# A change to a kernel

A Trainium2 kernel in Tile. Each change is traced through the code before it is run; then its result is given, and at the end why.

## The inputs

From the reference program:

~~~python
D_MODEL = 1024
BATCH = 1
SEQ = 512
DEPTH = 4
DEC_BATCH = 8
DEC_SEQ = 4
PAST_LEN = 4096
PAGE_SIZE = 128
N_MIXERS = 4
N_POOL_L = (DEPTH + 3) // 4
N_CONV_L = (DEPTH + 2) // 4
N_GM_L = (DEPTH + 1) // 4
N_SC_L = DEPTH // 4
POOL_WINDOWS = (2, 4, 8, 16)
N_POOL_GROUPS = len(POOL_WINDOWS)
POOL_GROUP = D_MODEL // N_POOL_GROUPS
POOL_BUF = max(POOL_WINDOWS) - 1
CONV_WIDTH = 31
D_CONV = D_MODEL
CONV_BUF = CONV_WIDTH - 1
CHUNK = 128
D_GM = D_MODEL
N_GM_GROUPS = 4
GM_GROUP = D_GM // N_GM_GROUPS
SC_WIDTH = 3
SC_BUF = SC_WIDTH - 1
D_FF = -(-8 * D_MODEL // (3 * 256)) * 256
EPS = 1e-6
kernel_name = 'hybrid_pool_conv_gmlp_shortconv_decode_step'
_drawn_inputs = setup_inputs
def setup_inputs(seed: int = 0) -> dict:
    key = jax.random.key(seed)
    ks = iter(jax.random.split(key, 40))
    f32 = jnp.float32
    def nrm(shape, scale):
        return jax.random.normal(next(ks), shape, f32) * scale
    def gain(shape):
        return 1.0 + nrm(shape, 0.1)
    D = D_MODEL
    return {
        'x_prompt': nrm((BATCH, SEQ, D), 1.0),
        'x_sample': nrm((DEC_BATCH, DEC_SEQ, D), 1.0),
        'state_pool': nrm((N_POOL_L, DEC_BATCH, POOL_BUF, D), 1.0),
        'state_conv': nrm((N_CONV_L, DEC_BATCH, CONV_BUF, D_CONV), 0.5),
        'state_shortconv': nrm((N_SC_L, DEC_BATCH, SC_BUF, D), 1.0),
        'norm_mix': gain((DEPTH, D)),
        'norm_ffn': gain((DEPTH, D)),
        'norm_final': gain((D,)),
        'pool_w': nrm((N_POOL_L, N_POOL_GROUPS, POOL_GROUP, POOL_GROUP), POOL_GROUP ** -0.5),
        'pool_scale': gain((N_POOL_L, D)),
        'conv_w_in': nrm((N_CONV_L, D, 2 * D_CONV), D ** -0.5),
        'conv_b_in': nrm((N_CONV_L, 2 * D_CONV), 0.02),
        'conv_dw': nrm((N_CONV_L, CONV_WIDTH, D_CONV), CONV_WIDTH ** -0.5),
        'conv_dw_b': nrm((N_CONV_L, D_CONV), 0.02),
        'conv_ln_g': gain((N_CONV_L, D_CONV)),
        'conv_ln_b': nrm((N_CONV_L, D_CONV), 0.02),
        'conv_w_out': nrm((N_CONV_L, D_CONV, D), D_CONV ** -0.5),
        'gm_w_in': nrm((N_GM_L, D, 2 * D_GM), D ** -0.5),
        'gm_ln_g': gain((N_GM_L, D_GM)),
        'gm_ln_b': nrm((N_GM_L, D_GM), 0.02),
        'gm_w_s': nrm((N_GM_L, N_GM_GROUPS, CHUNK, CHUNK), CHUNK ** -0.5),
        'gm_b_s': gain((N_GM_L, N_GM_GROUPS, CHUNK)),
        'gm_w_out': nrm((N_GM_L, D_GM, D), D_GM ** -0.5),
        'sc_w_in': nrm((N_SC_L, D, 3 * D), D ** -0.5),
        'sc_conv': nrm((N_SC_L, SC_WIDTH, D), SC_WIDTH ** -0.5),
        'sc_w_out': nrm((N_SC_L, D, D), D ** -0.5),
        'ffn_w_in': nrm((DEPTH, D, 2 * D_FF), D ** -0.5),
        'ffn_w_out': nrm((DEPTH, D_FF, D), D_FF ** -0.5),
    }
def setup_inputs(seed=0):
    import zlib
    import numpy as np
    out = dict(_drawn_inputs(seed))
    spreads = {}
    factors = {'conv_b_in': 2.752, 'conv_ln_b': 4.567, 'gm_ln_b': 2.86}
    for name, (base, spread) in spreads.items():
        noise = np.random.default_rng([zlib.crc32(name.encode()), seed]).standard_normal(out[name].shape)
        drawn = base * np.exp(spread * noise) if base else spread * noise
        out[name] = __import__('jax').numpy.asarray(drawn.astype(out[name].dtype))
    for name, factor in factors.items():
        out[name] = (out[name] * factor).astype(out[name].dtype)
    return out
~~~

## The kernel

This version passes the check below.

~~~python
from contextlib import ExitStack
import concourse.bass as bass
import concourse.tile as tile
from concourse import mybir
from concourse._compat import with_exitstack
from concourse.masks import make_identity
F32 = mybir.dt.float32
F32R = mybir.dt.float32r
I32 = mybir.dt.int32
AF = mybir.ActivationFunctionType
ALU = mybir.AluOpType
PSUM = bass.MemoryType.PSUM
P = 128
D = 1024
NC = D // P
SEQ = 512
DB, DS = 8, 4
NS = DB * DS
DFF = 2816
NF = DFF // P
HF = NF // 2
DEPTH = 4
EPS = 1e-6
WIN = (2, 4, 8, 16)
PB, CB, SB = 15, 30, 2
CW, SW = 31, 3
CH = 128
NG = 4
HP = SEQ // 2
HW = (HP, HP + NS)
HO = (0, HP)
NT = SEQ + NS
TW = HP + NS
C_MIX = 0
C_FFN = C_MIX + DEPTH * NC
C_FIN = C_FFN + DEPTH * NC
C_PSC = C_FIN + NC
C_CB = C_PSC + NC
C_DW = C_CB + 2 * NC
C_DWB = C_DW + CW * NC
C_LNG = C_DWB + NC
C_LNB = C_LNG + NC
C_SC = C_LNB + NC
N_COL = C_SC + SW * NC
PM = {
    "first": (0, P, P), "same": (512, P, P), "new": (1024, NS, NS),
    "state": (1152, NS, DB * PB), "prev": (1280, 16, P),
}
PM_COLS = 1536
@with_exitstack
def trunk_kernel(
    ctx: ExitStack,
    tc: tile.TileContext,
    xA, xB, xt, xs, g0, pmc, par, st_pool, st_conv, st_sc,
    w_pool, w_cin, w_cout, w_gin, w_gout, w_sin, w_sout, w_fin, w_fout,
    gm_g, gm_b, wsT, wsS, gm_bs,
    o_y, o_pp, o_ps, o_psn, o_cp, o_cs, o_vp, o_vs, o_sp, o_ss,
):
    nc = tc.nc
    A, B = 0, 1
    cp = ctx.enter_context(tc.tile_pool(name="cp", bufs=1))
    ap = ctx.enter_context(tc.tile_pool(name="ap", bufs=NBUF))
    wp = ctx.enter_context(tc.tile_pool(name="wp", bufs=WBUF))
    sp = ctx.enter_context(tc.tile_pool(name="sp", bufs=1))
    pp = ctx.enter_context(tc.tile_pool(name="pp", bufs=8, space=PSUM))
    ctx.enter_context(tc.manual_schedule())
    dve, act, pool = nc.vector, nc.scalar, nc.gpsimd
    def T(name, dt=F32):
        return ap.tile([P, TW], dt, tag="A", name=name)
    def PS(name):
        return pp.tile([P, 512], F32, tag="ps", name=name)
    def b3(v, n=DB):
        return v.rearrange("p (b l) -> p b l", b=n)
    x = [cp.tile([P, NC, HW[h]], F32, tag=f"x{h}", name=f"x{h}") for h in (A, B)]
    colsT = cp.tile([P, N_COL], F32, tag="par", name="colsT")
    cpre = cp.tile([P, NC, CB], F32, tag="cpre", name="cpre")
    ones = cp.tile([P, P], F32, tag="ones", name="ones")
    dve.memset(ones, 1.0)
    def col(i):
        return colsT[:, i : i + 1]
    class Step:
        def __init__(self, loads, mm, evac, flush=False, fill=0.0):
            self.loads, self.mm, self.evac = loads, mm, evac
            self.flush, self.fill = flush, fill
    class Load:
        def __init__(self, src, n, name, share=0):
            self.src, self.n, self.name, self.share = src, n, name, share
            self.raw = self.hi = self.lo = None
        def dma(self):
            self.raw = wp.tile([P, 1024], F32, tag="raw", name=f"raw_{self.name}")[:, : self.n]
            nc.sync.dma_start(self.raw, self.src)
        def split(self):
            n, k = self.n, self.n - self.share
            raw = self.raw
            self.hi = wp.tile([P, 1024], F32R, tag="hi", name=f"hi_{self.name}")[:, :n]
            act.copy(self.hi, raw)
            self.lo = wp.tile([P, 1024], F32R, tag="lo", name=f"lo_{self.name}")[:, :n]
            dve.tensor_sub(self.lo[:, :k], raw[:, :k], self.hi[:, :k].bitcast(F32))
            if self.share:
                pool.tensor_sub(self.lo[:, k:], raw[:, k:], self.hi[:, k:].bitcast(F32))
        def tiles(self):
            for k in range(self.n // P):
                s = slice(k * P, (k + 1) * P)
                yield self.hi[:, s], self.lo[:, s]
    class Stream:
        def __init__(self):
            self.steps, self.loads = [], []
            self.nd = self.ns = 0
            self.pending, self.jobs, self.credit = [], [], 0.0
        def add(self, loads, mm, evac, flush=False, fill=0.0):
            for l in loads:
                if l not in self.loads[-6:]:
                    self.loads.append(l)
            self.steps.append(Step(loads, mm, evac, flush, fill))
        def do(self, fn):
            self.steps.append(fn)
        def job(self, gen):
            self.jobs.append(gen)
        def background(self, budget):
            self.credit = min(self.credit + budget, 2 * budget)
            while self.jobs and self.credit > 0:
                try:
                    v = next(self.jobs[0])
                except StopIteration:
                    self.jobs.pop(0)
                    continue
                if v is None:
                    return
                self.credit -= v
        def drain(self):
            while self.jobs:
                for _ in self.jobs.pop(0):
                    pass
        def advance(self):
            self.pending = [g for g in self.pending if next(g, self) is not self]
        def run(self):
            cur = -1
            for st in self.steps:
                if not isinstance(st, Step):
                    st()
                    continue
                for l in st.loads:
                    cur = max(cur, self.loads.index(l))
                while self.nd < min(cur + 1 + AHEAD, len(self.loads)):
                    self.loads[self.nd].dma()
                    self.nd += 1
                while self.ns < min(cur + 1 + AHEAD, len(self.loads)):
                    self.loads[self.ns].split()
                    self.ns += 1
                while self.nd < min(cur + 1 + AHEAD + WBUF, len(self.loads)):
                    self.loads[self.nd].dma()
                    self.nd += 1
                if st.flush:
                    while self.pending:
                        self.advance()
                ps = st.mm([t for l in st.loads for t in l.tiles()])
                self.advance()
                self.pending.append(st.evac(ps))
                self.background(st.fill)
            while self.pending:
                self.advance()
    S = Stream()
    def mm(wt, acts, halves, name):
        ps = {h: PS(f"ps_{name}_{h}") for h in halves}
        last = len(wt) - 1
        for k, (hi, lo) in enumerate(wt):
            for i, (w, part) in enumerate(((hi, 0), (hi, 1), (lo, 0))):
                for h in halves:
                    nc.tensor.matmul(
                        ps[h][:, : HW[h]],
                        w,
                        acts[h][k][part][:, : HW[h]],
                        start=(k == 0 and i == 0),
                        stop=(k == last and i == 2),
                    )
        return ps
    def rsqrt_(ms, shape_of, mk):
        wi, t = mk("ri"), mk("rt")
        wv, tv = shape_of(wi), shape_of(t)
        dve.tensor_scalar(wv.bitcast(I32), ms.bitcast(I32), 1, None, op0=ALU.logical_shift_right)
        dve.tensor_scalar(wv.bitcast(I32), wv.bitcast(I32), -1, -575186465, op0=ALU.mult, op1=ALU.add)
        for k in (64.0, 16.0, 4.0):
            dve.scalar_tensor_tensor(tv, wv, k, wv, op0=ALU.mult, op1=ALU.mult)
            dve.tensor_mul(tv, tv, ms)
            dve.scalar_tensor_tensor(wv, tv, -3.0, wv, op0=ALU.add, op1=ALU.mult)
        return wi
    def col_rsqrt(acc, h, name):
        w = HW[h]
        ps = PS(f"st_{name}")
        nc.tensor.matmul(ps[:, :w], ones, acc[:, :w], start=True, stop=True)
        ms = T(f"ms_{name}")
        dve.tensor_scalar(ms[:, :w], ps[:, :w], 1.0 / D, EPS, op0=ALU.mult, op1=ALU.add)
        return rsqrt_(ms[:, :w], lambda t: t[:, :w], lambda n: T(f"{n}_{name}"))
    class Norm:
        def __init__(self, gcol, name):
            self.g, self.name = gcol, name
            self.acc = [None, None]
            self.hs = [[None] * NC, [None] * NC]
            self.r = [None, None]
            self.sq = {}
        def square(self, h, c):
            w = HW[h]
            q = self.sq[h, c] = T(f"sq_{self.name}_{h}_{c}")
            act.activation(q[:, :w], x[h][:, c, :], AF.Square)
        def add_square(self, h, c, eng):
            w = HW[h]
            q = self.sq.pop((h, c))
            if c == 0:
                self.acc[h] = q
            else:
                eng.tensor_add(self.acc[h][:, :w], self.acc[h][:, :w], q[:, :w])
        def hi(self, h, c):
            t = T(f"hH_{self.name}_{h}_{c}", F32R)
            act.activation(t[:, : HW[h]], x[h][:, c, :], AF.Identity, scale=col(self.g + c))
            self.hs[h][c] = (t, None)
        def lo(self, h, c):
            w = HW[h]
            hi = self.hs[h][c][0]
            t = T(f"hL_{self.name}_{h}_{c}", F32R)
            dve.scalar_tensor_tensor(
                t[:, :w], x[h][:, c, :], col(self.g + c), hi[:, :w].bitcast(F32),
                op0=ALU.mult, op1=ALU.subtract,
            )
            self.hs[h][c] = (hi, t)
        def finish(self, h):
            if self.r[h] is None:
                self.r[h] = col_rsqrt(self.acc[h], h, f"{self.name}_{h}")
    def feed(n, hcs, eng):
        for h, c in hcs:
            n.hi(h, c)
        for h, c in hcs:
            n.square(h, c)
        yield
        for h, c in hcs:
            n.lo(h, c)
        for h, c in hcs:
            n.add_square(h, c, eng)
    def split(src, w, name):
        hi = T(f"H_{name}", F32R)
        lo = T(f"L_{name}", F32R)
        act.copy(hi[:, :w], src)
        return hi, lo
    def split_lo(parts, src, w, eng):
        hi, lo = parts
        eng.tensor_sub(lo[:, :w], src, hi[:, :w].bitcast(F32))
    def add_x(ps, h, c):
        w = HW[h]
        dve.tensor_add(x[h][:, c, :], ps[:, :w], x[h][:, c, :])
    def cols_of(src, name, share):
        return [Load(src[:, i], 1024, f"{name}_{i}", share) for i in range(2)]
    def ffn(layer, n, nxt, halves=(0, 1), rel=False, fill=(0.0, 0.0), tail=0):
        eng = pool if rel else dve
        hn = "".join(map(str, halves))
        for pi, (j0, j1) in enumerate(((0, HF), (HF, NF))):
            K = j1 - j0
            acts = [[None] * K, [None] * K]
            sil = {}
            def gate_evac(ps, j):
                for h in halves:
                    n.finish(h)
                for h in halves:
                    w = HW[h]
                    t = sil[j, h] = T(f"t_{layer}_{j}_{h}")
                    dve.tensor_mul(t[:, :w], ps[h][:, :w], n.r[h][:, :w])
                    act.activation(t[:, :w], t[:, :w], AF.Silu)
                yield
            def up_evac(ps, j, acts, j0):
                q = {}
                for h in halves:
                    w = HW[h]
                    q[h] = T(f"q_{layer}_{j}_{h}")
                    dve.tensor_mul(q[h][:, :w], ps[h][:, :w], n.r[h][:, :w])
                for h in halves:
                    w = HW[h]
                    t = sil.pop((j, h))
                    eng.tensor_mul(q[h][:, :w], q[h][:, :w], t[:, :w])
                    acts[h][j - j0] = split(q[h][:, :w], w, f"p_{layer}_{j}_{h}")
                yield
                for h in halves:
                    w = HW[h]
                    split_lo(acts[h][j - j0], q[h][:, :w], w, eng)
            for j in range(j0, j1):
                lg, lu = cols_of(w_fin[layer, j], f"fi{layer}_{j}_{hn}", 320 if rel else 0)
                S.add([lg], lambda wt, j=j: mm(wt, n.hs, halves, f"g{layer}_{j}"),
                      lambda ps, j=j: gate_evac(ps, j), flush=(j == j0), fill=fill[0])
                S.add([lu], lambda wt, j=j: mm(wt, n.hs, halves, f"u{layer}_{j}"),
                      lambda ps, j=j, acts=acts, j0=j0: up_evac(ps, j, acts, j0), fill=fill[0])
            def out_evac(ps, m, hs, last):
                for h in hs:
                    add_x(ps[h], h, m)
                if last and layer + 1 < DEPTH:
                    yield from feed(nxt, [(h, m) for h in hs], eng)
                elif last:
                    for h in hs:
                        nxt.square(h, m)
                    yield
                    for h in hs:
                        nxt.add_square(h, m, eng)
                yield
            ks = (j0 + (K + 1) // 2, j1)
            lds = []
            for m in range(NC):
                src = w_fout[layer, m]
                nm = f"fo{layer}_{pi}_{m}_{hn}"
                lds.append([
                    Load(src[:, a * P : b * P], (b - a) * P, f"{nm}_{a}", 192 if rel else 0)
                    for a, b in ((j0, ks[0]), ks)
                ])
            seq = [(m, halves) for m in range(NC)]
            if pi == 1 and tail:
                seq = [(m, halves) for m in range(NC - tail)]
                seq += [(m, (h,)) for h in halves for m in range(NC - tail, NC)]
            for i, (m, hs) in enumerate(seq):
                S.add(lds[m],
                      lambda wt, m=m, hs=hs, acts=acts: mm(wt, acts, hs, f"o{layer}_{pi}_{m}"),
                      lambda ps, m=m, hs=hs, last=(pi == 1): out_evac(ps, m, hs, last),
                      flush=(i == 0), fill=fill[1])
    def out_proj(src, acts, n, name, halves=(0, 1), rel=False, fill=0.0, between=None):
        hn = "".join(map(str, halves))
        eng = pool if rel else dve
        def evac(ps, m):
            for h in halves:
                add_x(ps[h], h, m)
            yield from feed(n, [(h, m) for h in halves], eng)
        for q in range(NC // 2):
            for i, l in enumerate(cols_of(src[q], f"{name}_{q}_{hn}", 320 if rel else 0)):
                m = 2 * q + i
                S.add([l], lambda wt, m=m: mm(wt, acts, halves, f"{name}_{m}"),
                      lambda ps, m=m: evac(ps, m), flush=(m == 0), fill=fill)
                if between:
                    between(m)
    blocks = [(A, 0, P), (A, P, P), (B, 0, P), (B, P, P), (B, HP, NS)]
    consts = cp.tile([P, PM_COLS], F32, tag="consts", name="pm")
    def pm(g, kind):
        o, n, _ = PM[kind]
        return consts[:, o + g * n : o + (g + 1) * n]
    def q4(t):
        return [t[:, 256 * g : 256 * (g + 1)] for g in range(NG)]
    ht = []
    t = wp.tile([P, 1024], F32, tag="hi", name="ht_0")
    nc.sync.dma_start(t, xt[0])
    ht.append(q4(t))
    ht.append([T(f"ht_1_{g}") for g in range(NG)])
    for g in range(NG):
        act.dma_start(ht[1][g][:, :256], q4(xt[1])[g])
    gBt = wp.tile([P, 1024], F32, tag="lo", name="gB")
    nc.sync.dma_start(gBt, g0.partition_broadcast(P)[:, 0, :])
    gB = q4(gBt)
    act.dma_start(consts, pmc)
    wpool = [Load(w_pool[:, i], 1024, f"pool{i}") for i in range(2)]
    for l in wpool:
        l.dma()
    nc.sync.dma_start(x[A], xA)
    act.dma_start(colsT, par)
    for b in (2, 3):
        ht.append([T(f"ht_{b}_{g}") for g in range(NG)])
        for g in range(NG):
            act.dma_start(ht[b][g][:, :256], q4(xt[b])[g])
    ht.append([T(f"ht_4_{g}") for g in range(NG)])
    stt = [T(f"stp_{g}") for g in range(NG)]
    for g in range(NG):
        pool.dma_start(ht[4][g][:NS, :256], q4(xs)[g])
        pool.dma_start(stt[g][: DB * PB, :256], q4(st_pool)[g])
    nf0 = Norm(C_FFN, "f0")
    def pool_half(h):
        w = HW[h]
        bl = [b for b in range(5) if blocks[b][0] == h]
        nb = len(bl)
        mv = sp.tile([P, nb, 2], F32, tag=f"pmv{h}", name=f"pmv{h}")
        dve.memset(mv, 1.0)
        for i, b in enumerate(bl):
            n = blocks[b][2]
            st = sp.tile([P, NG, 6], F32, tag=f"pst{b}", name=f"pst{b}")
            for g in range(NG):
                dve.bn_stats(out=st[:n, g, :], in_=ht[b][g][:n, :256])
            dve.bn_aggr(out=mv[:n, i, :], in_=st[:n])
            yield 1.4
        ms = sp.tile([P, nb], F32, tag=f"pms{h}", name=f"pms{h}")
        dve.tensor_mul(ms, mv[:, :, 0], mv[:, :, 0])
        dve.scalar_tensor_tensor(ms, ms, EPS, mv[:, :, 1], op0=ALU.add, op1=ALU.add)
        rs = rsqrt_(ms, lambda t: t, lambda n: sp.tile([P, nb], F32, tag=f"p{n}{h}", name=f"p{n}{h}"))
        yield 2.5
        for g in range(NG):
            for i, b in enumerate(bl):
                n = blocks[b][2]
                v = ht[b][g][:n, :256]
                dve.scalar_tensor_tensor(
                    v, v, rs[:n, i : i + 1], gB[g][:n, :256], op0=ALU.mult, op1=ALU.mult
                )
                gs = slice(256 * g, 256 * (g + 1))
                if b == 3:
                    nc.sync.dma_start(o_pp[:, gs], v[P - PB :])
                if b == 4:
                    nc.sync.dma_start(o_psn[:, gs], v)
            yield 1.0
        dact = [None] * NC
        def means(c):
            g = c // 2
            pd = PS(f"pd_{h}_{c}")
            mms = []
            for b in bl:
                _, o, n = blocks[b]
                if n == P:
                    mms.append((ht[b], P, o, P, pm(g, "first" if b == 0 else "same"), True))
                    if b > 0:
                        mms.append((ht[b - 1], P, o, 16, pm(g, "prev"), False))
                else:
                    mms.append((ht[b], NS, o, NS, pm(g, "new")[:NS], True))
                    mms.append((stt, DB * PB, o, NS, pm(g, "state")[: DB * PB], False))
            for i, (t, k, o, n, rhs, start) in enumerate(mms):
                nc.tensor.matmul(
                    pd[:, o : o + n], t[g][:k, (c % 2) * P : (c % 2 + 1) * P], rhs,
                    start=start, stop=(i + 1 == len(mms) or mms[i + 1][5]),
                )
            return pd
        def dsplit(c, pd):
            dact[c] = split(pd[:, :w], w, f"d_{h}_{c}")
            split_lo(dact[c], pd[:, :w], w, dve)
        def project(c):
            g = c // 2
            src = wpool[g // 2]
            wt = []
            for k in range(2):
                s = slice((g % 2) * 512 + k * 256 + (c % 2) * P, (g % 2) * 512 + k * 256 + (c % 2 + 1) * P)
                wt.append((src.hi[:, s], src.lo[:, s]))
            return mm(wt, {h: dact[2 * g : 2 * g + 2]}, (h,), f"pw_{c}")[h]
        def residual(c, ps):
            dve.scalar_tensor_tensor(
                x[h][:, c, :], ps[:, :w], col(C_PSC + c), x[h][:, c, :], op0=ALU.mult, op1=ALU.add
            )
            return feed(nf0, [(h, c)], pool)
        pend = []
        for c in range(0, NC, 2):
            pds = [means(c), means(c + 1)]
            yield None
            for i in range(2):
                dsplit(c + i, pds[i])
                yield 0.5
        if h == A:
            for l in wpool:
                l.split()
        prev = None
        for c in range(0, NC, 2):
            pss = [project(c), project(c + 1)]
            yield None
            fs = [residual(c, pss[0]), residual(c + 1, pss[1])]
            for f in fs:
                next(f)
            yield 0.8
            for f in fs:
                next(f, None)
            yield 0.8
    S.do(lambda: [None for _ in pool_half(A)])
    def load_b():
        act.dma_start(x[B], xB)
        act.dma_start(o_ps, st_pool.rearrange("(b l) d -> b l d", b=DB)[:, DS:, :])
        S.job(pool_half(B))
    S.do(load_b)
    n1 = Norm(C_MIX + NC, "n1")
    ffn(0, nf0, n1, (A,), fill=FILL0)
    S.do(S.drain)
    ext = [[None] * NC, [None] * NC]
    cv = [[None] * NC, [None] * NC]
    accm = [None, None]
    cact = [[None] * NC, [None] * NC]
    LS = CB + DS
    def conv_in(h, fill):
        w = HW[h]
        sig, exts = {}, {}
        def gate_evac(ps, c):
            n1.finish(h)
            t = sig[c] = T(f"ct_{h}_{c}")
            dve.tensor_mul(t[:, :w], ps[h][:, :w], n1.r[h][:, :w])
            act.activation(t[:, :w], t[:, :w], AF.Sigmoid, bias=col(C_CB + NC + c))
            yield
        def a_mm(wt, c):
            e = ext[h][c] = T(f"ce_{h}_{c}")
            if h == A:
                pool.memset(e[:, :CB], 0.0)
            else:
                pool.tensor_copy(e[:, :CB], cpre[:, c, :])
                es = exts[c] = T(f"cs_{c}")
                nc.sync.dma_start(es[:, : DB * LS], st_conv[c])
            return mm(wt, n1.hs, (h,), f"ca_{c}")
        def a_evac(ps, c):
            e = ext[h][c]
            q = T(f"cq_{h}_{c}")
            t = sig.pop(c)
            dve.tensor_mul(q[:, :w], ps[h][:, :w], n1.r[h][:, :w])
            ba = col(C_CB + c)
            ev = None
            if h == B:
                ev = b3(exts[c][:, : DB * LS])
                dve.scalar_tensor_tensor(
                    ev[:, :, CB:], b3(q[:, HP:w]), ba, b3(t[:, HP:w]), op0=ALU.add, op1=ALU.mult
                )
            dve.scalar_tensor_tensor(
                e[:, CB : CB + HP], q[:, :HP], ba, t[:, :HP], op0=ALU.add, op1=ALU.mult
            )
            if h == A:
                pool.tensor_copy(cpre[:, c, :], e[:, HP : HP + CB])
            else:
                nc.sync.dma_start(o_cp[:, c, :], e[:, HP : HP + CB])
                nc.sync.dma_start(o_cs[:, c], ev[:, :, DS:])
            S.job(conv_taps(h, c, e, ev))
            if c == NC - 1:
                S.job(conv_norm(h))
            yield
        for c in range(NC):
            la, lg = cols_of(w_cin[c], f"ci{c}_{h}", 320)
            S.add([lg], lambda wt, c=c: mm(wt, n1.hs, (h,), f"cg_{c}"),
                  lambda ps, c=c: gate_evac(ps, c), flush=(c == 0), fill=fill)
            S.add([la], lambda wt, c=c: a_mm(wt, c), lambda ps, c=c: a_evac(ps, c), fill=fill)
    def conv_taps(h, c, e, ev):
        w = HW[h]
        cc = cv[h][c] = T(f"cc_{h}_{c}")
        c2 = T(f"c2_{h}_{c}")
        outs = (cc[:, :HP], c2[:, :HP])
        prs = []
        if ev is not None:
            for t in range(DS):
                pr = T(f"cw_{c}_{t}")
                pv = b3(pr[:, : DB * CW])
                taps = colsT[:, C_DW + c : C_DW + CW * NC : NC].unsqueeze(1).to_broadcast([P, DB, CW])
                pool.tensor_mul(pv, ev[:, :, t : t + CW], taps)
                prs.append(pv)
        for k in range(CW):
            o = outs[k % 2]
            wk = col(C_DW + k * NC + c)
            src = e[:, k : k + HP]
            if k == 0:
                dve.tensor_scalar(o, src, wk, col(C_DWB + c), op0=ALU.mult, op1=ALU.add)
            elif k == 1:
                dve.tensor_scalar(o, src, wk, None, op0=ALU.mult)
            else:
                dve.scalar_tensor_tensor(o, src, wk, o, op0=ALU.mult, op1=ALU.add)
            if k % 2:
                yield 0.8
        if ev is not None:
            for t, pv in enumerate(prs):
                so = b3(cc[:, HP:w])[:, :, t : t + 1]
                dve.tensor_reduce(so, pv, axis=mybir.AxisListType.X, op=ALU.add)
            pool.tensor_scalar(cc[:, HP:w], cc[:, HP:w], col(C_DWB + c), None, op0=ALU.add)
            yield 1.2
        dve.tensor_add(outs[0], outs[0], outs[1])
        if c == 0:
            accm[h] = T(f"cm_{h}")
            act.copy(accm[h][:, :w], cc[:, :w])
        else:
            pool.tensor_add(accm[h][:, :w], accm[h][:, :w], cc[:, :w])
        yield 0.7
    def conv_norm(h):
        w = HW[h]
        yield None
        pm_ = PS(f"cmean_{h}")
        nc.tensor.matmul(pm_[:, :w], ones, accm[h][:, :w], start=True, stop=True)
        yield None
        mu = T(f"cmu_{h}")
        dve.tensor_scalar(mu[:, :w], pm_[:, :w], 1.0 / D, None, op0=ALU.mult)
        av = T(f"cva_{h}")
        sq = []
        for c in range(NC):
            cc = cv[h][c][:, :w]
            dve.tensor_sub(cc, cc, mu[:, :w])
            s = av if c == 0 else T(f"csq_{h}_{c}")
            act.activation(s[:, :w], cc, AF.Square)
            if c:
                pool.tensor_add(av[:, :w], av[:, :w], s[:, :w])
            yield 0.4
        yield None
        yield None
        rs = col_rsqrt(av, h, f"cln_{h}")
        yield 5.0
        for c in range(NC):
            cc = cv[h][c][:, :w]
            dve.tensor_mul(cc, cc, rs[:, :w])
            act.activation(cc, cc, AF.Silu, bias=col(C_LNB + c), scale=col(C_LNG + c))
            cact[h][c] = split(cc, w, f"cn_{h}_{c}")
            yield 0.4
            if c:
                split_lo(cact[h][c - 1], cv[h][c - 1][:, :w], w, dve)
                yield 0.4
        split_lo(cact[h][NC - 1], cv[h][NC - 1][:, :w], w, dve)
    nf1 = Norm(C_FFN + NC, "f1")
    n2 = Norm(C_MIX + 2 * NC, "n2")
    conv_in(A, FILLZ)
    ffn(0, nf0, n1, (B,), rel=True, fill=FILLR)
    S.do(S.drain)
    conv_in(B, FILLZ)
    out_proj(w_cout, cact, nf1, "co", (A,), rel=True, fill=FILLZ)
    ffn(1, nf1, n2, (A,), rel=True, fill=FILLR)
    S.do(S.drain)
    out_proj(w_cout, cact, nf1, "co", (B,))
    ffn(1, nf1, n2, (B,))
    gk = {}
    def gm_consts():
        k = cp.tile([P, PM_COLS], F32, tag="consts", name="gk")
        ws = k[:, :512].rearrange("p (g t) -> p g t", g=NG)
        bs = k[:, 512:1024].rearrange("p (g t) -> p g t", g=NG)
        wss = k[:NS, 1024:1152].rearrange("p (g t) -> p g t", g=NG)
        ident = k[:, 1152:1280]
        make_identity(nc, ident)
        nc.sync.dma_start(ws, wsT)
        nc.sync.dma_start(wss, wsS)
        nc.sync.dma_start(bs, gm_bs.partition_broadcast(P))
        for g in range(NG):
            for w_, n in ((ws, CH), (wss, NS)):
                pool.affine_select(
                    out=w_[:, g, :], in_=w_[:, g, :], pattern=[[1, n]],
                    compare_op=ALU.is_ge, fill=0.0, base=0, channel_multiplier=-1,
                )
        gk.update(ws=ws, bs=bs, wss=wss, ident=ident)
        for nm, src in (("g", gm_g), ("b", gm_b)):
            gk["ln" + nm] = []
            for g in range(NG):
                t = T(f"ln{nm}{g}")
                nc.sync.dma_start(t[:, :256], q4(src)[g].partition_broadcast(P)[:, 0, :])
                gk["ln" + nm].append(t)
    S.do(gm_consts)
    vT = [[None] * NG for _ in blocks]
    bst = [sp.tile([P, NG, 6], F32, tag=f"bst{b}", name=f"bst{b}") for b in range(5)]
    uu = [[None] * NC, [None] * NC]
    vf = [[None] * NC, [None] * NC]
    gact = [[None] * NC, [None] * NC]
    def gm_evac(ps, m):
        for h in (A, B):
            n2.finish(h)
        for h in (A, B):
            w = HW[h]
            t = T(f"gt_{m}_{h}")
            dve.tensor_mul(t[:, :w], ps[h][:, :w], n2.r[h][:, :w])
            act.activation(t[:, :w], t[:, :w], AF.Gelu_apprx_tanh)
            if m < NC:
                vf[h][m] = t
            else:
                uu[h][m - NC] = t
        yield
        if m < NC and m % 2:
            q = m // 2
            pts = {}
            for bb in ((0, 1), (2, 3), (4,)):
                pt = PS(f"vt_{q}_{bb[0]}")
                for j, b in enumerate(bb):
                    h, o, n = blocks[b]
                    pts[b] = pt[:n, j * 256 : (j + 1) * 256]
                    for i in range(2):
                        nc.tensor.transpose(
                            pts[b][:, i * P : (i + 1) * P], vf[h][2 * q + i][:, o : o + n], gk["ident"]
                        )
            yield
            for b, (h, o, n) in enumerate(blocks):
                v = vT[b][q] = T(f"vT_{b}_{q}")
                act.copy(v[:n, :256], pts[b])
            for b, (h, o, n) in enumerate(blocks):
                dve.bn_stats(out=bst[b][:n, q, :], in_=vT[b][q][:n, :256])
            if q == NG - 1:
                S.job(gm_norm())
    def gm_norm():
        mv = sp.tile([P, 5, 2], F32, tag="mv", name="mv")
        dve.memset(mv, 1.0)
        for b, (h, o, n) in enumerate(blocks):
            dve.bn_aggr(out=mv[:n, b, :], in_=bst[b][:n])
        ms = sp.tile([P, 5], F32, tag="gms", name="gms")
        dve.tensor_scalar(ms, mv[:, :, 1], EPS, None, op0=ALU.add)
        rs = rsqrt_(ms, lambda t: t, lambda n: sp.tile([P, 5], F32, tag=f"g{n}", name=f"g{n}"))
        yield 3.0
        for g in range(NG):
            for b, (h, o, n) in enumerate(blocks):
                v = vT[b][g][:n, :256]
                dve.tensor_scalar(
                    v, v, mv[:n, b, 0:1], rs[:n, b : b + 1], op0=ALU.subtract, op1=ALU.mult
                )
            yield 1.5
            for b, (h, o, n) in enumerate(blocks):
                v = vT[b][g][:n, :256]
                (pool if b in (0, 2) else dve).tensor_mul(v, v, gk["lng"][g][:n, :256])
            yield 1.1
            for b, (h, o, n) in enumerate(blocks):
                v = vT[b][g][:n, :256]
                (pool if b in (0, 2) else dve).tensor_add(v, v, gk["lnb"][g][:n, :256])
                if b == 3:
                    nc.sync.dma_start(o_vp[:, g * 256 : (g + 1) * 256], v)
                if b == 4:
                    nc.sync.dma_start(o_vs[:, g * 256 : (g + 1) * 256], v)
            yield 1.1
    def mix_mm(c, h):
        g = c // 2
        pmx = PS(f"mix_{c}_{h}")
        for b, (hb, o, n) in enumerate(blocks):
            if hb == h:
                nc.tensor.matmul(
                    pmx[:, o : o + n], vT[b][g][:n, (c % 2) * P : (c % 2 + 1) * P],
                    gk["ws"][:, g, :] if n == P else gk["wss"][:, g, :], start=True, stop=True,
                )
        return pmx
    def mix_evac(pmx, c, h):
        g = c // 2
        w = HW[h]
        y = T(f"gy_{c}_{h}")
        bs = gk["bs"]
        dve.tensor_add(
            b3(y[:, :HP], 2), b3(pmx[:, :HP], 2), bs[:, g : g + 1, :].to_broadcast([P, 2, CH])
        )
        if h == B:
            dve.tensor_add(
                b3(y[:, HP:w]), b3(pmx[:, HP:w]), bs[:, g : g + 1, :DS].to_broadcast([P, DB, DS])
            )
        dve.tensor_mul(y[:, :w], y[:, :w], uu[h][c][:, :w])
        gact[h][c] = split(y[:, :w], w, f"gy_{c}_{h}")
        return y
    def mix_evacs(pss, hs, c):
        ys = {h: mix_evac(pss[h], c, h) for h in hs}
        yield
        for h in hs:
            split_lo(gact[h][c], ys[h][:, : HW[h]], HW[h], pool if h == A else dve)
    def mix_step(c, hs=(0, 1)):
        S.add([], lambda wt: {h: mix_mm(c, h) for h in hs}, lambda ps: mix_evacs(ps, hs, c), flush=False)
    nf2 = Norm(C_FFN + 2 * NC, "f2")
    for q in range(NC):
        for i, l in enumerate(cols_of(w_gin[q], f"gi{q}", 0)):
            m = 2 * q + i
            S.add([l], lambda wt, m=m: mm(wt, n2.hs, (A, B), f"gv_{m}"),
                  lambda ps, m=m: gm_evac(ps, m), flush=(m == 0), fill=4.5)
            if m == 2 * NC - 3:
                S.do(S.drain)
            if m >= 2 * NC - 2:
                for c in range(4 * i, 4 * i + 4):
                    mix_step(c, (A,))
    out_proj(w_gout, gact, nf2, "go", (A,), between=lambda m: mix_step(m, (B,)))
    out_proj(w_gout, gact, nf2, "go", (B,))
    n3 = Norm(C_MIX + 3 * NC, "n3")
    ffn(2, nf2, n3)
    r2 = [None, None]
    sext = [[None] * NC, [None] * NC]
    sexs = [None] * NC
    sconv = [[None] * NC, [None] * NC]
    sact = [[None] * NC, [None] * NC]
    sgate = {}
    LS3 = SB + DS
    def cg_evac(ps, c):
        for h in (A, B):
            n3.finish(h)
            w = HW[h]
            if c == 0:
                r2[h] = T(f"r2_{h}")
                dve.tensor_mul(r2[h][:, :w], n3.r[h][:, :w], n3.r[h][:, :w])
            t = sgate[h] = T(f"st_{h}_{c}")
            dve.tensor_mul(t[:, :w], ps[h][:, :w], r2[h][:, :w])
        yield
    def xv_mm(wt, c):
        for h in (A, B):
            e = sext[h][c] = T(f"se_{h}_{c}")
            if h == A:
                pool.memset(e[:, :SB], 0.0)
        es = sexs[c] = T(f"ss_{c}")
        nc.sync.dma_start(es[:, : DB * LS3], st_sc[c])
        return mm(wt, n3.hs, (A, B), f"sx_{c}")
    def taps3(out, view, c):
        dve.tensor_scalar(out, view(0), col(C_SC + c), None, op0=ALU.mult)
        for k in range(1, SW):
            dve.scalar_tensor_tensor(
                out, view(k), col(C_SC + k * NC + c), out, op0=ALU.mult, op1=ALU.add
            )
    def xv_evac(ps, c):
        for h in (A, B):
            dve.tensor_mul(sext[h][c][:, SB : SB + HP], ps[h][:, :HP], sgate[h][:, :HP])
        w = HW[B]
        ev = b3(sexs[c][:, : DB * LS3])
        dve.tensor_mul(ev[:, :, SB:], b3(ps[B][:, HP:w]), b3(sgate[B][:, HP:w]))
        pool.tensor_copy(sext[B][c][:, :SB], sext[A][c][:, HP : HP + SB])
        nc.sync.dma_start(o_sp[:, c, :], sext[B][c][:, HP : HP + SB])
        nc.sync.dma_start(o_ss[:, c], ev[:, :, DS:])
        yield
        for h in (A, B):
            y = sconv[h][c] = T(f"sy_{h}_{c}")
            taps3(y[:, :HP], lambda k: sext[h][c][:, k : k + HP], c)
        taps3(b3(y[:, HP:w]), lambda k: ev[:, :, k : k + DS], c)
    def bg_evac(ps, c):
        ts = {}
        for h in (A, B):
            w = HW[h]
            t = ts[h] = T(f"sg_{h}_{c}")
            dve.tensor_mul(t[:, :w], ps[h][:, :w], n3.r[h][:, :w])
        for h in (A, B):
            w = HW[h]
            t = ts[h]
            dve.tensor_mul(t[:, :w], t[:, :w], sconv[h][c][:, :w])
            sact[h][c] = split(t[:, :w], w, f"sy_{h}_{c}")
        yield
        for h in (A, B):
            split_lo(sact[h][c], ts[h][:, : HW[h]], HW[h], dve)
    for c in range(NC):
        lc, lx = cols_of(w_sin[c], f"si{c}", 0)
        S.add([lc], lambda wt, c=c: mm(wt, n3.hs, (A, B), f"sc_{c}"),
              lambda ps, c=c: cg_evac(ps, c), flush=(c == 0))
        S.add([lx], lambda wt, c=c: xv_mm(wt, c), lambda ps, c=c: xv_evac(ps, c))
        if c % 2 == 1:
            for i, l in enumerate(cols_of(w_sin[NC + c // 2], f"sb{c}", 0)):
                S.add([l], lambda wt, cb=c - 1 + i: mm(wt, n3.hs, (A, B), f"sbg_{cb}"),
                      lambda ps, cb=c - 1 + i: bg_evac(ps, cb))
    nf3 = Norm(C_FFN + 3 * NC, "f3")
    out_proj(w_sout, sact, nf3, "so")
    nl = Norm(C_FIN, "nl")
    ffn(3, nf3, nl, tail=2)
    S.run()
    for h in (A, B):
        nl.finish(h)
        w = HW[h]
        for c in range(NC):
            y = T(f"y_{h}_{c}")
            dve.scalar_tensor_tensor(
                y[:, :w], x[h][:, c, :], col(C_FIN + c), nl.r[h][:, :w], op0=ALU.mult, op1=ALU.mult
            )
            (nc.sync if c % 2 else act).dma_start(o_y[c, :, HO[h] : HO[h] + w], y[:, :w])
WBUF = 4
AHEAD = 3
NBUF = 110
FILL0 = (1.5, 2.0)
FILLZ = 1.5
FILLR = (1.6, 2.2)
_OUTS = [
    (NC, P, NT), (PB, D), (DB, PB - DS, D), (NS, D), (P, NC, CB), (P, NC, DB, CB),
    (CH, D), (NS, D), (P, NC, SB), (P, NC, DB, SB),
]
def _pool_matrix():
    import numpy as np
    out = np.zeros((P, PM_COLS), np.float32)
    s, t = np.arange(P)[:, None], np.arange(P)[None, :]
    for g, win in enumerate(WIN):
        same = ((s <= t) & (t - s < win)) / win - (s == t)
        first = ((s <= t) & (t - s < win)) / np.minimum(win, t + 1) - (s == t)
        prev = (t + P - s < win) / win
        b, e = s // DS, t // DS
        new = ((b == e) & (s <= t) & (t - s < win)) / win - (s == t)
        state = ((s // PB == e) & (t % DS + PB - s % PB < win)) / win
        for name, m in (("same", same), ("first", first), ("prev", prev), ("new", new), ("state", state)):
            o, n, rows = PM[name]
            out[:rows, o + g * n : o + (g + 1) * n] = m[:rows, :n]
    return out
def _layout(i):
    import numpy as np
    a = {k: np.asarray(v) for k, v in i.items()}
    c = np.ascontiguousarray
    xt = np.concatenate([a["x_prompt"].reshape(SEQ, D), a["x_sample"].reshape(NS, D)], 0)
    fm = xt.T.reshape(NC, P, NT).transpose(1, 0, 2)
    def cols(m):
        m = m.reshape(-1, NC, P)
        return m.transpose(2, 0, 1).reshape(P, -1)
    par = np.concatenate(
        [
            cols(a["norm_mix"]), cols(a["norm_ffn"]), cols(a["norm_final"]), cols(a["pool_scale"]),
            cols(a["conv_b_in"]), cols(a["conv_dw"]), cols(a["conv_dw_b"]), cols(a["conv_ln_g"]),
            cols(a["conv_ln_b"]), cols(a["sc_conv"]),
        ],
        1,
    )
    def state(s, n):
        s = np.concatenate([s[0], np.zeros((DB, DS, D), s.dtype)], 1)
        return c(s.transpose(2, 0, 1).reshape(NC, P, DB * (n + DS)))
    def units(w, order):
        M = w.shape[1]
        t = w.reshape(NC, P, M // P, P)[:, :, order, :]
        t = t.reshape(NC, P, len(order) // 2, 2, P)
        return c(t.transpose(2, 1, 3, 0, 4).reshape(len(order) // 2, P, 2, 1024))
    pair = lambda n: [k * n + j for j in range(n) for k in range(2)]
    w_pool = a["pool_w"][0].reshape(NG, 2, P, 256).transpose(2, 0, 1, 3).reshape(P, 2, 1024)
    gin = list(range(NC, 2 * NC)) + list(range(NC))
    sin = [o for j in range(NC) for o in (NC + j, 2 * NC + j)] + list(range(NC))
    w_fin = np.stack([units(a["ffn_w_in"][l], pair(NF)) for l in range(DEPTH)])
    fo = a["ffn_w_out"].reshape(DEPTH, NF, P, NC, P)
    w_fout = fo.transpose(0, 3, 2, 1, 4).reshape(DEPTH, NC, P, NF * P)
    ws = a["gm_w_s"][0]
    wsT = ws.transpose(2, 0, 1)
    wsS = np.zeros((DB, DS, NG, DB, DS), ws.dtype)
    for b in range(DB):
        wsS[b, :, :, b, :] = ws[:, :DS, :DS].transpose(2, 0, 1)
    ident = list(range(NC))
    return dict(
        xA=c(fm[:, :, :HP]), xB=c(fm[:, :, HP:]), xt=c(xt[:SEQ].reshape(SEQ // P, P, D)), xs=c(xt[SEQ:]), g0=a["norm_mix"][:1], pmc=_pool_matrix(), par=c(par),
        st_pool=a["state_pool"].reshape(DB * PB, D), st_conv=state(a["state_conv"], CB),
        st_sc=state(a["state_shortconv"], SB),
        w_pool=c(w_pool), w_cin=units(a["conv_w_in"][0], pair(NC)),
        w_cout=units(a["conv_w_out"][0], ident), w_gin=units(a["gm_w_in"][0], gin),
        w_gout=units(a["gm_w_out"][0], ident), w_sin=units(a["sc_w_in"][0], sin),
        w_sout=units(a["sc_w_out"][0], ident), w_fin=c(w_fin), w_fout=c(w_fout),
        gm_g=a["gm_ln_g"], gm_b=a["gm_ln_b"], wsT=c(wsT), wsS=c(wsS.reshape(NS, NG, NS)),
        gm_bs=a["gm_b_s"][0],
    )
def kernel(**inputs):
    import numpy as np
    import concourse.bacc as _bacc
    import concourse.tile as _tile
    from concourse import mybir as _mybir
    from concourse.bass_utils import run_bass_kernel_spmd as _run
    laid = _layout(inputs)
    nc = _bacc.Bacc("TRN2", target_bir_lowering=False, num_devices=1)
    arrays, args = {}, []
    for name, v in laid.items():
        arrays[f"in_{name}"] = v
        args.append(nc.dram_tensor(f"in_{name}", v.shape, _mybir.dt.from_np(v.dtype), kind="ExternalInput").ap())
    for i, shape in enumerate(_OUTS):
        args.append(nc.dram_tensor(f"out_{i}", shape, F32, kind="ExternalOutput").ap())
    with _tile.TileContext(nc) as tc:
        trunk_kernel(tc, *args)
    r = _run(nc, [arrays], core_ids=[0])
    y, pp, ps, psn, cp, cs, vp, vs, sp, ss = (r.results[0][f"out_{i}"] for i in range(len(_OUTS)))
    y = y.reshape(D, NT).T
    c = np.ascontiguousarray
    def pst(t):
        return c(t.transpose(2, 1, 0).reshape(1, 1, -1, D))
    def sst(t):
        return c(t.transpose(2, 3, 1, 0).reshape(1, DB, -1, D))
    return (
        c(y[:SEQ].reshape(1, SEQ, D)), c(y[SEQ:].reshape(DB, DS, D)), pp.reshape(1, 1, PB, D), np.concatenate([ps, psn.reshape(DB, DS, D)], 1)[None], pst(cp), sst(cs),
        vp.reshape(1, 1, CH, D), vs.reshape(1, DB, DS, D), pst(sp), sst(ss),
    )
~~~

## The check

Each version is built for the chip and then run in the instruction-level simulator with its race detector on. The run must end, and the outputs must be finite and agree with the reference within bounds. A version can fail by a data race, a semaphore race, a deadlock, NaN or inf, wrong values, a read of memory that it has not written, or a refusal by the build. The simulator fills memory that was never written with NaN and refuses most reads of bytes that still belong to an earlier tile. Tile gives a tile its slot at its first write; tiles of one tag take their slots in the order in which the code first writes them, while other ready work may be reordered; a deadlock over slots is found when the kernel is built. The race detector takes semaphore waits and drains, with what follows from them, as order. Queue order serves between TensorE's matmuls and transposes, except in the row-tile case below; on another engine it does not order a compute instruction's write after an earlier compute instruction's read, whatever the distance. It also counts as data races, when nothing orders them, two engines on one PSUM bank and 32-partition quadrant, reads included; two matmuls from different row tiles of one tiling mode into one bank and quadrant; and two Pool instructions in which different Q7 cores both read or both write the same 16 partitions, the cores being counted from each operand's start partition. A wait on an engine's compute instruction covers its earlier compute instructions. Most reads of SBUF or PSUM bytes last written under another tensor's name are refused, padding included.

## Change 1, to the kernel above

~~~diff
--- before.py
+++ after.py
@@ -60,7 +60,7 @@
     A, B = 0, 1
     cp = ctx.enter_context(tc.tile_pool(name="cp", bufs=1))
     ap = ctx.enter_context(tc.tile_pool(name="ap", bufs=NBUF))
-    wp = ctx.enter_context(tc.tile_pool(name="wp", bufs=WBUF))
+    wp = ctx.enter_context(tc.tile_pool(name="wp", bufs=1))
     sp = ctx.enter_context(tc.tile_pool(name="sp", bufs=1))
     pp = ctx.enter_context(tc.tile_pool(name="pp", bufs=8, space=PSUM))
     ctx.enter_context(tc.manual_schedule())
@@ -87,14 +87,15 @@
             self.src, self.n, self.name, self.share = src, n, name, share
             self.raw = self.hi = self.lo = None
         def dma(self):
-            self.raw = wp.tile([P, 1024], F32, tag="raw", name=f"raw_{self.name}")[:, : self.n]
+            self.raw = wp.tile([P, 1024], F32, tag="raw", name=f"raw_{self.name}", bufs=NRAW)[:, : self.n]
             nc.sync.dma_start(self.raw, self.src)
-        def split(self):
+        def high(self):
+            self.hi = wp.tile([P, 1024], F32R, tag="hi", name=f"hi_{self.name}", bufs=AHI + 1)[:, : self.n]
+            act.copy(self.hi, self.raw)
+        def low(self):
             n, k = self.n, self.n - self.share
             raw = self.raw
-            self.hi = wp.tile([P, 1024], F32R, tag="hi", name=f"hi_{self.name}")[:, :n]
-            act.copy(self.hi, raw)
-            self.lo = wp.tile([P, 1024], F32R, tag="lo", name=f"lo_{self.name}")[:, :n]
+            self.lo = wp.tile([P, 1024], F32R, tag="lo", name=f"lo_{self.name}", bufs=ALO + 1)[:, :n]
             dve.tensor_sub(self.lo[:, :k], raw[:, :k], self.hi[:, :k].bitcast(F32))
             if self.share:
                 pool.tensor_sub(self.lo[:, k:], raw[:, k:], self.hi[:, k:].bitcast(F32))
@@ -105,7 +106,7 @@
     class Stream:
         def __init__(self):
             self.steps, self.loads = [], []
-            self.nd = self.ns = 0
+            self.nd = self.nh = self.nl = 0
             self.pending, self.jobs, self.credit = [], [], 0.0
         def add(self, loads, mm, evac, flush=False, fill=0.0):
             for l in loads:
@@ -133,6 +134,22 @@
                     pass
         def advance(self):
             self.pending = [g for g in self.pending if next(g, self) is not self]
+        def fetch(self, cur):
+            end = len(self.loads)
+            hi, lo = min(cur + 1 + AHI, end), min(cur + 1 + ALO, end)
+            while self.nl < lo or self.nh < hi:
+                if self.nl < self.nh and self.nl < lo:
+                    self.loads[self.nl].low()
+                    self.nl += 1
+                    continue
+                while self.nd < min(self.nl + NRAW, end):
+                    self.loads[self.nd].dma()
+                    self.nd += 1
+                self.loads[self.nh].high()
+                self.nh += 1
+            while self.nd < min(self.nl + NRAW, end):
+                self.loads[self.nd].dma()
+                self.nd += 1
         def run(self):
             cur = -1
             for st in self.steps:
@@ -141,15 +158,7 @@
                     continue
                 for l in st.loads:
                     cur = max(cur, self.loads.index(l))
-                while self.nd < min(cur + 1 + AHEAD, len(self.loads)):
-                    self.loads[self.nd].dma()
-                    self.nd += 1
-                while self.ns < min(cur + 1 + AHEAD, len(self.loads)):
-                    self.loads[self.ns].split()
-                    self.ns += 1
-                while self.nd < min(cur + 1 + AHEAD + WBUF, len(self.loads)):
-                    self.loads[self.nd].dma()
-                    self.nd += 1
+                self.fetch(cur)
                 if st.flush:
                     while self.pending:
                         self.advance()
@@ -337,13 +346,13 @@
     def q4(t):
         return [t[:, 256 * g : 256 * (g + 1)] for g in range(NG)]
     ht = []
-    t = wp.tile([P, 1024], F32, tag="hi", name="ht_0")
+    t = wp.tile([P, 1024], F32, tag="hi", name="ht_0", bufs=AHI + 1)
     nc.sync.dma_start(t, xt[0])
     ht.append(q4(t))
     ht.append([T(f"ht_1_{g}") for g in range(NG)])
     for g in range(NG):
         act.dma_start(ht[1][g][:, :256], q4(xt[1])[g])
-    gBt = wp.tile([P, 1024], F32, tag="lo", name="gB")
+    gBt = wp.tile([P, 1024], F32, tag="lo", name="gB", bufs=ALO + 1)
     nc.sync.dma_start(gBt, g0.partition_broadcast(P)[:, 0, :])
     gB = q4(gBt)
     act.dma_start(consts, pmc)
@@ -438,7 +447,8 @@
                 yield 0.5
         if h == A:
             for l in wpool:
-                l.split()
+                l.high()
+                l.low()
         prev = None
         for c in range(0, NC, 2):
             pss = [project(c), project(c + 1)]
@@ -812,8 +822,7 @@
                 y[:, :w], x[h][:, c, :], col(C_FIN + c), nl.r[h][:, :w], op0=ALU.mult, op1=ALU.mult
             )
             (nc.sync if c % 2 else act).dma_start(o_y[c, :, HO[h] : HO[h] + w], y[:, :w])
-WBUF = 4
-AHEAD = 3
+NRAW, AHI, ALO = 4, 3, 2
 NBUF = 110
 FILL0 = (1.5, 2.0)
 FILLZ = 1.5
~~~

### Trace

1. Diff hunks in order.
 - Pool `wp`: default `bufs=WBUF` becomes `bufs=1`, so each `wp.tile` must carry its own count.
 - `Load`: `dma` takes tag `raw` with `NRAW`=4. `split` becomes `high` (tag `hi`, `AHI + 1`=4, ACT copy) and `low` (tag `lo`, `ALO + 1`=3, DVE and Pool subtraction).
 - `Stream.__init__`: `ns` is replaced by `nh` and `nl`.
 - New `fetch(cur)`, which issues DMAs, highs and lows.
 - `run`: three loops are replaced by `self.fetch(cur)`.
 - `ht_0` in tag `hi` with 4 slots, `gB` in tag `lo` with 3 slots.
 - `pool_half(A)`: `l.high()` then `l.low()`.
 - Constants: `NRAW, AHI, ALO = 4, 3, 2`, with `WBUF` and `AHEAD` removed.

2. Names. Do any uses of `WBUF`, `AHEAD`, `.split()` on a load or `self.ns` remain? The pool line, the `run` loops and the `l.split()` line are all rewritten. The remaining `split(...)` calls are the free function. Every `wp.tile` call (`raw`, `hi`, `lo`, `ht_0`, `gB`) now has a count. The new globals are set at module level before `kernel` is called. No name error arises.

3. Space. Per partition `wp` held 3 tags × 4 × 4096 bytes. Now it holds (4+4+3) × 4096, which is 4096 bytes less. Memory shrinks.

4. `fetch`, first trip at cur=0. `hi` = 4 and `lo` = 3, with nl=nh=nd=0.
 - nl<nh is false, so the DMAs for loads 0..3 go out (limit nl+4=4), then high 0.
 - Then low 0, DMA 4, high 1, low 1, DMA 5, high 2, low 2, DMA 6, high 3.
 - nl=3 and nh=4, so the loop ends.
 - Trailing DMAs run to nl+4=7, and all are already out.
 Is any high issued before its DMA? nh < nl+NRAW holds each time, since high n follows low n-1. At the end of the list nh cannot pass `end`, because `hi` is capped. Raw counts are sound: DMA n is issued after low n-4, whose reads end the raw tile's use. The two pool raw tiles are finished by `low` in half A before any stream DMA. This part closes on `min(self.nl + NRAW, end)`.

5. Middle trip, out-projection of an FFN, with two loads per step and a flush. Let p be the last load used, so cur=p+2. Lows p+3 and p+4 are issued. With three slots holding p, p+1 and p+2, p+3 takes p's slot and p+4 takes the slot of p+1, which this step's matmuls read.
 The flush then puts `split_lo` of the last activation on DVE (on Pool with `rel`), behind low p+4. Does the matmul need that split before it frees p+1? `mm` walks tiles in k order. Load p+1 carries the first `(K + 1) // 2` = 6 tiles, which need activations 0..5, split several steps earlier. The matmuls for k=0..5 finish without the late split, and low p+4 can proceed. No cycle forms here. The hi depth matches the former depth of 4 with look-ahead 3, and the same k order serves it.

6. The start of the kernel needs its own count, because tag `lo` also holds long-lived tiles. First writes of `lo` in code order:
 - `nc.sync.dma_start(gBt, ...)` for `gB`
 - `lo_pool0` and `lo_pool1`, in `l.low()` inside `pool_half(A)`
 - the low of `fi0_0`, load 0, by the first FFN step.
 There are three slots, so `gB`, `lo_pool0` and `lo_pool1` fill them all. The fourth tile must wait for one of them to be released.

7. When is `gB` last read? `pool_half(h)` multiplies by `gB[g][:n, :256]` for every block of its half, so `pool_half(B)` (blocks 2, 3, 4) reads it too. When are `lo_pool0` and `lo_pool1` last read? In `project(c)`, via `src.lo[:, s]`, called again for half B. All three therefore live until half B has progressed.

8. When is half B emitted? `load_b` does `S.job(pool_half(B))`; the generator body has not started. In `run`, a function step executes `st()` and `continue`, with no `background`. The next item is FFN 0, half A, step 0. It calls `self.fetch(cur)` first, then `st.mm`, and only after that `self.background(st.fill)`. No `gB` read of half B can precede `fetch`.
 With fill 1.5, the three statistics yields of 1.4, then 2.5, then four scaling yields of 1.0 take several steps. The last `gB` read is emitted around step 6 or 7, and the pool lows are read later still.

9. Follow the fourth low. `dve.tensor_sub(self.lo[:, :k], ...)` of load 0 is the first write of `lo_fi0_0`, so it needs `gB`'s slot. That slot frees only after half B's `dve.scalar_tensor_tensor(v, v, rs..., gB[g]...)`. That instruction sits on the same DVE queue, behind the subtraction, and program order is kept under `tc.manual_schedule()`. ScalarE and VectorE queues are strict FIFO, as the Trainium skill's PSUM page states, so a blocked subtraction holds back every later DVE instruction. It waits on its own successor.
 The other slots give no way out. `lo_pool0` and `lo_pool1` free after half B's projection matmuls, which sit on PE behind `mm` of step 0, which itself needs `lo_fi0_0`.

10. Why did the former counts survive this? There were 4 lo slots, with `gB` and two pool tiles held, leaving one spare. Low 0 took the spare, low 1 waited for step 0's matmuls, low 2 for step 1's, and so on. Those matmuls needed only lows already issued, so the chain moved until half B released `gB`. The new count removes exactly that spare. On tag `hi` there are 4 slots: `ht_0` is last read in half A's `means` (block 2 uses `ht[1]` as previous) and so frees, leaving two working slots.

11. Could reordering rescue it? Half B's scaling depends on `ht`, `rs` and `gB`, not on step 0, so a free scheduler could hoist it. The kernel asks for manual order, and the printed lines show no hoist. The remaining doubt is limited to that.

12. Weighing. Names, space, raw rotation and the two-load flush step all close. The lo tag has three slots, all held by `gB`, `lo_pool0` and `lo_pool1`, when the first FFN low needs one, and their releases lie behind that write on DVE and PE. This depends on no timing and should be met while slots are assigned, before simulation. The forecast is a deadlock over slots found by the build.

Verdict before the run: it deadlocks (chance of passing: 4 in 100).

### Result

The version deadlocked.

~~~text
DeadlockException: Deadlock detected!
Tile raw_fi0_2_0_0_378 (needed by I-379, InstDMACopy from kernel.py::91) is waiting for a slot of tag 'raw' of pool 'wp' (bufs=4); all of that tag's slots are held by raw_fi0_0_0_0_366, raw_fi0_0_0_1_368, raw_fi0_1_0_0_370, raw_fi0_1_0_1_372.
Tile lo_fi0_0_0_0_376 (needed by I-377, InstTensorTensor from kernel.py::99) is waiting for a slot of tag 'lo' of pool 'wp' (bufs=3); all of that tag's slots are held by gB_89, lo_pool0_239, lo_pool1_243.
Tile hi_fi0_1_0_0_386 (needed by I-387, InstTensorCopy from kernel.py::94) is waiting for a slot of tag 'hi' of pool 'wp' (bufs=4); all of that tag's slots are held by hi_fi0_0_0_0_374, hi_fi0_0_0_1_380, hi_pool0_237, hi_pool1_241.
If the tiles on a line above must be live at the same time, raise bufs= for their tag or give some of them another tag.
  line 912, in kernel: with _tile.TileContext(nc) as tc:
~~~

## Trying a fix

Steps 6 to 10 found it: `lo_fi0_0` meets `bufs=3`, held by `gB`, `lo_pool0`, `lo_pool1`; the `raw` and `hi` lines follow. The same count starves `tail=2`, whose `lds[6]` and `lds[7]` keep four lows live, so `lo` needs four slots; moving `gB` alone would not do.

~~~diff
--- before.py
+++ after.py
@@ -96,5 +96,5 @@
             n, k = self.n, self.n - self.share
             raw = self.raw
-            self.lo = wp.tile([P, 1024], F32R, tag="lo", name=f"lo_{self.name}", bufs=ALO + 1)[:, :n]
+            self.lo = wp.tile([P, 1024], F32R, tag="lo", name=f"lo_{self.name}", bufs=ALO + 2)[:, :n]
             dve.tensor_sub(self.lo[:, :k], raw[:, :k], self.hi[:, :k].bitcast(F32))
             if self.share:
@@ -353,5 +353,5 @@
     for g in range(NG):
         act.dma_start(ht[1][g][:, :256], q4(xt[1])[g])
-    gBt = wp.tile([P, 1024], F32, tag="lo", name="gB", bufs=ALO + 1)
+    gBt = wp.tile([P, 1024], F32, tag="lo", name="gB", bufs=ALO + 2)
     nc.sync.dma_start(gBt, g0.partition_broadcast(P)[:, 0, :])
     gB = q4(gBt)
~~~

One `lo` slot stays free beside `gB` and the pool lows, so low s+2 waits for step s+1, where the old look-ahead waited for step s+2. The tail's four lows fit. The `wp` total returns to 12 tiles of 4096 bytes, which fitted before; `hi` keeps its former depth and look-ahead. The remaining risk is the changed order of DMAs and lows in `fetch`, which recounts without a cycle. A pass is expected. Chance of passing: 93 in 100.

The patched version passed the check.

The run confirms that four `lo` slots let the build order the instructions and the outputs agree; the patched version was not run on a chip. It does not test the tail alone, nor prove that moving `gB` alone would fail. The patch cures the fault and adds no order. It gives up the 4096 bytes per partition that the change had freed, but keeps the separate `high` and `low` look-aheads.

## Why change 1 failed

The deciding rule comes from the check as stated: a tile needs a slot at its first write, and the build stops when every slot of its tag is held by a tile whose release must itself wait for that write. In the passing kernel `WBUF = 4` left one spare `lo` slot beside the setup tiles; the change's `bufs=ALO + 1` removed it, and `ALO + 2` restores it.

On a chip. The build stops while the instructions are being ordered, so no program exists and nothing reaches a chip.

The trace in hindsight. The forecast before the first run was right. Steps 6 to 9 decided it, and they hold. Step 10's count of the old spare and of two working `hi` slots agrees with the message, which also settles step 11's doubt about a hoist.

The trace missed one place, which no run tested alone. With `ffn(3, nf3, nl, tail=2)` the last two output columns run for half A and then again for half B, so their four loads must be live together. With three `lo` slots the fourth low needs the slot of an earlier one, and the last readers of the first three stand on PE behind half A's matmuls for the last column, which read that fourth low. Step 5 tried only loads used by one step. The patched version has four `lo` slots and four `hi` slots there.

To carry over. When a change lowers a tag's slot count, list every tile that shares the tag, setup tiles with deferred readers and loads revisited by later steps included. Count those live at each new first write, and check whether their last readers must wait for that write, through data or through a place behind it in a queue.
